# A change to a kernel

A Trainium2 kernel in Tile. Each change is traced through the code before it is run; then its result is given, and at the end why.

## The inputs

From the reference program:

~~~python
D_MODEL = 1024
BATCH = 1
SEQ = 256
DEPTH = 2
D_MIX = D_MODEL
HEAD_DIM = 64
DIFF_HEADS = D_MIX // 256
DIFF_QK_DIM = HEAD_DIM
DIFF_V_DIM = 2 * HEAD_DIM
DSA_HEADS = D_MIX // 256
DSA_DIM = HEAD_DIM
IDX_HEADS = D_MIX // 128
IDX_DIM = HEAD_DIM
FOX_HEADS = D_MIX // 256
FOX_DIM = HEAD_DIM
DIFF_WIDTH = DIFF_HEADS * DIFF_V_DIM
DSA_WIDTH = DSA_HEADS * DSA_DIM
FOX_WIDTH = FOX_HEADS * FOX_DIM
DSA_TOPK_MAX = 256
Q_BLOCK = 128
ROPE_THETA = 10000.0
LN_EPS = 1e-5
SUBLN_EPS = 1e-5
NEG_INF = -1e30
DEEPNORM_ALPHA = (2 * DEPTH) ** 0.25
DEEPNORM_BETA = (8 * DEPTH) ** -0.25
IDX_WEIGHT_SCALE = (IDX_HEADS * IDX_DIM) ** -0.5
VALUE_COLS = ('diff_v', 'dsa_v', 'fox_v')
IN_WIDTH = sum(n for _, n in IN_SPLITS)
CTX_LEN = 256
GRID_W = 64
EPS = 1e-6
D_CONV = 512
CONV_WIDTH = 31
GLA_HEADS = 4
GLA_DK = 64
GLA_DV = 128
GLA_QK = GLA_HEADS * GLA_DK
GLA_V = GLA_HEADS * GLA_DV
GLA_RANK = 16
GLA_GATE_NORM = 16.0
GLA_CHUNK = 64
ATT_HEADS = 8
ATT_KV_HEADS = 2
ATT_HD = 64
def setup_inputs(seed=0):
    out = dict(first_inputs(seed))
    for name, value in second_inputs(seed + 1).items():
        if name != "x":
            out[name + "_2"] = value
    return out
def setup_inputs(seed=0):
    import zlib
    import numpy as np
    out = dict(_drawn_inputs(seed))
    spreads = {}
    factors = {'b_f': 64.0,
     'lam_q1': 4.398,
     'lam_k1': 4.757,
     'lam_q2': 5.287,
     'g_subln': 8.0,
     'norm_g_2': 8.0,
     'b_mod_2': 6.679,
     'b_in_2': 8.0,
     'conv_dw_b_2': 8.0,
     'conv_ln_g_2': 8.0,
     'conv_ln_b_2': 8.0,
     'gla_b_gate_2': 8.0,
     'gla_norm_g_2': 8.0,
     'q_norm_g_2': 8.0,
     'k_norm_g_2': 8.0}
    for name, (base, spread) in spreads.items():
        noise = np.random.default_rng([zlib.crc32(name.encode()), seed]).standard_normal(out[name].shape)
        drawn = base * np.exp(spread * noise) if base else spread * noise
        out[name] = jnp.asarray(drawn.astype(out[name].dtype))
    for name, factor in factors.items():
        out[name] = (out[name] * factor).astype(out[name].dtype)
    return out
~~~

## The kernel

This version passes the check below. Parts that the changes do not touch are left out, as marked.

~~~python
import itertools
import math
from contextlib import ExitStack
import numpy as np
import concourse.bass as bass
import concourse.tile as tile
from concourse import mybir
from concourse._compat import with_exitstack
F32 = mybir.dt.float32
F32R = mybir.dt.float32r
BF = mybir.dt.bfloat16
I32 = mybir.dt.int32
# ... lines 13 to 67 left out
class Ctx:
    pass
class WStream:
# ... lines 71 to 79 left out
    def _dma(self):
# ... lines 81 to 84 left out
        t = g.sp.tile([128, kk * n], F32, name=f'wr_{key}', tag='wraw', bufs=g.RAW)
        self.last = self.loads[key] = g.nc.sync.dma_start(t, src[off:off + 128 * kk * n].rearrange("(p n) -> p n", p=128))
# ... lines 87 to 95 left out
        wh = g.sp.tile([128, kk * n], F32R, name=f'wh_{key}', tag='wh', bufs=g.WB)
# ... lines 97 to 147 left out
    nc.scalar.activation(hi, src, AF.Copy if scalar_ap is None else AF.Identity, scale=sc)
# ... lines 149 to 153 left out
def block1(g, l, xTh, xTl, xtok, W, last, pre_out=lambda: None, hold=None, each=None):
# ... lines 155 to 160 left out
        ps = [pp.tile([128, 512], F32, name=f'g{l}{key}{tb}', tag='gm', bufs=g.GM) for tb in range(2)]
# ... lines 162 to 175 left out
    def rope(ps, c0, nh, dst, tb, name):
        src = ps[:, c0:c0 + 64 * nh].rearrange("p (h d) -> p h d", d=64)
        cos, sin = g.rope1[:, tb, 0, :], g.rope1[:, tb, 1, :]
        t = g.t2([128, 8, 64], name + 'rt')
# ... lines 180 to 197 left out
    def post_a(ps, tb):
        ra = g.t2([128, 8, 64], f'ra{l}{tb}')
# ... lines 200 to 203 left out
        pt = pp.tile([128, 3, 128], F32, name=f'at{l}{tb}', tag='at', bufs=g.AT)
# ... lines 205 to 210 left out
    def post_rope(ps, tb, dst, nm):
        r = g.t2([128, 8, 64], f'{nm}{l}{tb}')
        rope(ps, 0, 8, r, tb, f'{nm}{l}{tb}')
        transp(r.rearrange("p h d -> p (h d)"), 4, dst[:, :, tbs[tb]], f'{nm}{l}{tb}', 0.125 if nm == 'dq' else 1.0)
    def idx_scores(tb):
        K = 128 * (tb + 1)
        acc = g.t2([128, 2, 256], f'ia{l}{tb}')
# ... lines 218 to 222 left out
            two = [pp.tile([128, hpb, K], F32, name=f'is{l}{tb}{o + p}', tag='at', bufs=g.AT) for p in range(2)]
# ... lines 224 to 228 left out
        for hs, ps in banks:
            rl = g.t2([128, hpb, K], f'ir{l}{tb}{hs[0]}')
# ... lines 231 to 243 left out
        wk = g.t2([128, 2, 256], f'wk{l}{tb}')
# ... lines 245 to 255 left out
    def attend(tb, nh, first, score, v_of, width, name, out):
# ... lines 257 to 261 left out
        banks = [pp.tile([128, n, K], F32, name=f'{name}s{p}', tag='at', bufs=g.AT) for p in range(2)]
# ... lines 263 to 268 left out
        for hs, ps in zip(heads, banks):
            h0 = hs[0]
            nb = neg_max(g, ps, n, f'{name}{h0}')
            e = g.te([128, n, K], f'{name}e{h0}')
            for j, h in enumerate(hs):
                last = nc.scalar.activation(e[:, j, :], ps[:, j, :], AF.Exp, bias=nb[:, j:j + 1],
                                            accum_out=sums[:, h:h + 1])
            es.append(e)
        for p in range(2):
            pT = pp.tile([128, n, nk, 128], F32, name=f'{name}t{p}', tag='at', bufs=g.AT)
            for j in range(n):
                for b in range(nk):
                    t = nc.tensor.transpose(pT[:, j, b, :], es[p][:, j, tbs[b]], idf)
                    if last is not None:
                        g.wait(t, last)
                        last = None
# ... lines 285 to 288 left out
        for hs, eT in zip(heads, eTs):
            for j, h in enumerate(hs):
                for b in range(nk):
                    for i in range(2):
                        r = slice(64 * i, 64 * i + 64)
                        m = nc.tensor.matmul(po[r, h, :], eT[:, j, b, r], v_of(h, b), start=b == 0, stop=b == nk - 1)
                        if copied is not None:
                            g.wait(m, copied)
# ... lines 297 to 322 left out
    def scalars():
        lam = P('lam')
        ls = sp.tile([128, 2], F32, name=f'ls{l}', tag='ls', bufs=1)
        scr = g.t2([128, 64], f'lscr{l}')
# ... lines 327 to 337 left out
    def diff(tb, nlam):
        K, nk = 128 * (tb + 1), tb + 1
        po = pp.tile([128, 4, 128], F32, name=f'dfo{l}{tb}', tag='at', bufs=g.AT)
# ... lines 341 to 343 left out
        for h0 in range(0, 4, hpg):
            es, nbs = [], []
            banks = [pp.tile([128, hpg, K], F32, name=f'df{l}{tb}{h0}{m}', tag='at', bufs=g.AT) for m in range(2)]
# ... lines 347 to 352 left out
            for m in range(2):
                ps = banks[m]
                nb = neg_max(g, ps, hpg, f'df{l}{tb}{h0}{m}')
                e = g.te([128, hpg, K], f'dfe{l}{tb}{h0}{m}')
# ... lines 357 to 362 left out
            pT = pp.tile([128, hpg, nk, 128], F32, name=f'dft{l}{tb}{h0}', tag='at', bufs=g.AT)
            for j in range(hpg):
# ... lines 365 to 367 left out
                last = nc.vector.scalar_tensor_tensor(es[0][:, j, :], es[1][:, j, :], c, es[0][:, j, :], op0=OP.mult,
                                                      op1=OP.add)
            for j in range(hpg):
                for b in range(nk):
                    t = nc.tensor.transpose(pT[:, j, b, :], es[0][:, j, tbs[b]], idf)
                    if last is not None:
                        g.wait(t, last)
                        last = None
# ... lines 376 to 383 left out
        sq = g.t2([128, 128], f'dsq{l}{tb}')
# ... lines 385 to 411 left out
        ps = pp.tile([4, 256], F32, name=f'fc{l}', tag='at', bufs=g.AT)
# ... lines 413 to 446 left out
            ps = pp.tile([128, 512], F32, name=f'gF{l}{i}', tag='gm', bufs=g.GM)
# ... lines 448 to 450 left out
    def silu(c, ps, tb):
        tg = g.t2([128, 512], f'tg{l}{c}{tb}')
# ... lines 453 to 457 left out
        pt = pp.tile([128, 4, 128], F32, name=f'mt{l}{c}{tb}', tag='at', bufs=g.AT)
# ... lines 459 to 474 left out
        I=lambda: gemm('I', 512, lambda ps, tb: silu(1, ps, tb)),
# ... lines 476 to 488 left out
    if last:
# ... lines 490 to 497 left out
    g.after(nc.sync.dma_start(lrow, g.lnrow(l)), W.loads.get(f'{l}O00', W.last))
    lrow = [lrow[:, 0:1024], lrow[:, 1024:2048]]
    s2 = [sp.tile([128, 2], F32, name=f's2{l}{tb}', tag='s2', bufs=2) for tb in range(2)]
    def norm(tb):
        y = mixed[:, tb, :]
        nm = sp.tile([128, 1], F32, name=f'nm{l}{tb}', tag='nm', bufs=2)
        nc.vector.tensor_scalar(nm, s2[tb][:, 0:1], s2[tb][:, 1:2], -1.0 / 1024, op0=OP.add, op1=OP.mult)
        sq = g.t2([128, 1024], f'lsq{l}{tb}', BF)
# ... lines 506 to 508 left out
        nc.vector.scalar_tensor_tensor(t, y, nm, lrow[0], op0=OP.add, op1=OP.mult)
        r = rsqrt(g, ss, 1, 1.0 / 1024, 1e-5, f'ln{l}{tb}')
        for c in range(2):
            cs = slice(512 * c, 512 * c + 512)
            nc.vector.scalar_tensor_tensor(y[:, cs], t[:, cs], r, lrow[1][:, cs], op0=OP.mult, op1=OP.add)
            if not last:
# ... lines 515 to 525 left out
    def flip(y, tb, c, nm='y'):
        pt = pp.tile([128, 4, 128], F32, name=f'{nm}t{l}{tb}{c}', tag='at', bufs=g.AT)
# ... lines 528 to 540 left out
    pss = [pp.tile([128, 512], F32, name=f'go{l}{tb}0', tag='gm', bufs=g.GM) for tb in range(2)]
# ... lines 542 to 547 left out
        ps = pp.tile([128, 512], F32, name=f'go{l}{tb}1', tag='gm', bufs=g.GM)
# ... lines 549 to 552 left out
    if last:
# ... lines 554 to 614 left out
        ps = pp.tile([128, 256], F32, name=f'mod{l}{s}', tag='gm', bufs=g.GM)
# ... lines 616 to 624 left out
        pt = pp.tile([128, 2, 4, 2], F32, name=f'modt{l}{s}', tag='at', bufs=g.AT)
# ... lines 626 to 636 left out
def norm_prep(g, l, seqs, hT, a, n):
    nc, sp, pp = g.nc, g.sp, g.pp
    nm = f'np{l}{seqs[0][1]}{a}'
# ... lines 640 to 642 left out
    for j, (sT, w) in enumerate(seqs):
        pr = g.t2([128, 2, 256], f'{nm}pr{j}')
        for i in range(8 // nk):
            q = g.t2([128, nk, n], f'{nm}q{j}{i}')
# ... lines 647 to 664 left out
    for j, (sT, w) in enumerate(seqs):
        ts = slice(256 * w + a, 256 * w + a + n)
        for k in range(0, 8, nk):
            x = g.t2([128, nk, n], f'{nm}x{j}{k}')
# ... lines 669 to 677 left out
def block2(g, l, hT, res_of, W, out=None, then=lambda x: None):
# ... lines 679 to 686 left out
    t2 = lambda nm, w=512, dt=F32: g.t2([128, w], f'{nm}_{l}', dt)
# ... lines 688 to 691 left out
        wh, wl = W.get(f'{l}{key}')
        n = ts.stop - ts.start
        ps = pp.tile([128, 512], F32, name=f'f{l}{key}', tag='gm', bufs=g.GM)
# ... lines 695 to 698 left out
        ps = {tb: pp.tile([128, 512], F32, name=f't{l}{key}{tb}', tag='gm', bufs=g.GM) for tb in tbs}
# ... lines 700 to 714 left out
    def row(nm, n, parts=128):
        t = sp.tile([parts, n], F32, name=f'{nm}_{l}', tag='row', bufs=g.ROW)
        g.after(nc.sync.dma_start(t, g.rowsrc[nm](l)), W.last)
# ... lines 718 to 729 left out
    def qk_sq(src, nh, ss, nm):
        sq = t2(nm + 'sq', 64 * nh)
        nc.scalar.activation(sq, src, AF.Square)
        nc.vector.tensor_reduce(ss, sq.rearrange("p (h d) -> p h d", d=64), axis=AX.X, op=OP.add)
    def rope2(x, nh, tb, which, nm):
        cos, sin = g.rope2[l][:, which, 0, tb], g.rope2[l][:, which, 1, tb]
        t = t2(nm + 'rt', 64 * nh)
# ... lines 737 to 749 left out
    def post_k(ps, tb):
        kl = t2(f'kb{tb}', 224)
# ... lines 752 to 758 left out
        pt = pp.tile([96, 128], F32, name=f'lrt{l}{tb}', tag='at', bufs=g.AT)
# ... lines 760 to 772 left out
        pt = pp.tile([128, 128], F32, name=f'akt{l}{tb}', tag='at', bufs=g.AT)
# ... lines 774 to 780 left out
    def post_q(ps, tb):
        qb = t2(f'qb{tb}')
# ... lines 783 to 793 left out
    aoT = k8('aoT', [128, 4, NT])
    if full:
        tm('AKV', 3, (0, 1), 288, post_k)
        tm('AQ', 4, (0, 1), 512, post_q)
        tm('AKV', 3, (2, 3), 288, post_k, seq=full)
        tm('BQ', 4, (2, 3), 512, post_q, seq=full)
    else:
        tm('AQ', 4, (2, 3), 512, post_q)
        tm('AKV', 3, (2, 3), 288, post_k)
        tm('AKV', 3, (0, 1), 288, post_k)
    NS = NT // 256
    upad, ucv = [], []
    for i in range(4):
        pv = fm(f'Va{i}')
        pg = fm(f'Vb{i}')
        up = sp.tile([128, NS, 286], F32, name=f'up{l}{i}', tag='up', bufs=g.UP)
        upad.append(up)
        nc.gpsimd.memset(up[:, :, 0:15], 0.0)
        nc.gpsimd.memset(up[:, :, 271:286], 0.0)
        tg = tgt(f'vt{i}')
        nc.scalar.activation(tg, pg, AF.Tanh, scale=0.5, bias=hb[:, blk('glu', i)])
        mid = up[:, :, 15:271]
        nc.scalar.activation(mid, pv.rearrange("p (s t) -> p s t", t=256), AF.Identity, scale=0.5, bias=hb[:, blk('val', i)])
        nc.vector.scalar_tensor_tensor(mid, tg.rearrange("p (s t) -> p s t", t=256), 1.0, mid, op0=OP.add, op1=OP.mult)
    dw = g.dw[l]
    def conv_taps():
        for i in range(4):
            ucv.append(sp.tile([128, NT], F32, name=f'ucv{l}{i}', tag='up', bufs=g.UP))
            o = ucv[i].rearrange("p (s t) -> p s t", t=256)
            for j in range(31):
                src = upad[i][:, :, j:j + 256]
                if j == 0:
                    yield nc.vector.tensor_scalar(o, src, dw[:, i, 0:1], g.dwb[l][:, i:i + 1], op0=OP.mult, op1=OP.add)
                else:
                    yield nc.vector.scalar_tensor_tensor(o, src, dw[:, i, j:j + 1], o, op0=OP.mult, op1=OP.add)
    taps = conv_taps()
    def some_taps(n, anchor):
        for _ in range(n):
            t = next(taps, None)
            if t is not None:
                g.after(t, anchor)
    def scores(tb, kv):
        nm = f'at{l}{tb}{kv}'
        K = 256 if tb < 2 else 512
        q = qtok[:, tb - TB[0]].rearrange("p (h d) -> p h d", d=64)
        qd = g.t2([128, 4, 2, 64], nm + 'qd')
        nc.scalar.copy(qd, q[:, 4 * kv:4 * kv + 4, None, :].to_broadcast([128, 4, 2, 64]))
        pq = pp.tile([128, 4, 128], F32, name=nm + 'q', tag='at', bufs=g.AT)
        for h in range(4):
            nc.tensor.transpose(pq[:, h, :], qd[:, h].rearrange("p a d -> p (a d)"), idf)
        q1 = g.tq([128, 4, 128], nm + 'q1', F32R)
        q2 = g.tq([128, 4, 128], nm + 'q2', F32R)
        nc.scalar.copy(q1, pq)
        nc.vector.tensor_sub(q2[0:64], pq[0:64], q1[0:64].bitcast(F32))
        nc.gpsimd.memset(q2[64:128].bitcast(F32), 0.0)
        mx = sp.tile([128, 4], F32, name=nm + 'mx', tag='mx', bufs=6)
        yield q1, q2
        n = 512 // K
        for h in range(0, 4, n):
            ps = pp.tile([128, n, K], F32, name=f'{nm}s{h}', tag='at', bufs=g.AT)
            for j in range(n):
                nc.tensor.matmul(ps[:, j, :], q1[:, h + j, :], k12[:, 0, kv, 0:K], start=True, stop=False)
                nc.tensor.matmul(ps[:, j, :], q2[:, h + j, :], k12[:, 1, kv, 0:K], start=False, stop=True)
            nc.vector.tensor_reduce(mx[:, h:h + n], ps, axis=AX.X, op=OP.max)
            if h + n < 4:
                yield
        ms = sp.tile([128, 2, 4], F32R, name=nm + 'ms', tag='nb', bufs=6)
        nc.vector.tensor_scalar(ms[:, 0], mx, -1.0, None, op0=OP.mult)
        nc.vector.scalar_tensor_tensor(ms[:, 1], mx, -1.0, ms[:, 0].bitcast(F32), op0=OP.mult, op1=OP.subtract)
        pm = pp.tile([8, 128], F32, name=nm + 'mt', tag='at', bufs=g.AT)
        nc.tensor.transpose(pm, ms.bitcast(F32).rearrange("p a h -> p (a h)"), idf)
        some_taps(TAPS[l], nc.vector.tensor_mul(q2[64:72], pm[:, None, :].to_broadcast([8, 4, 128]),
                                                g.hm[0:8, :, None].to_broadcast([8, 4, 128])))
        yield
    def weigh(tb, kv, q1, q2):
        nm = f'at{l}{tb}{kv}'
        nk = 2 if tb < 2 else 4
        es = []
        for b in range(nk):
            bs = slice(128 * b, 128 * b + 128)
# ... lines 874 to 880 stand in the diff
                yield
        po = pp.tile([128, 4, 66], F32, name=nm + 'po', tag='at', bufs=g.AT)
        for b, e in enumerate(es):
            for h in range(4):
                for i in range(2):
                    r = slice(64 * i, 64 * i + 64)
                    m = nc.tensor.matmul(po[r, h, 0:65], e[:, h, r], av2[:, b, kv, 0:65], start=b == 0 and h == 0,
# ... lines 888 to 894 stand in the diff
        o = t2(nm + 'o', 256)
        nc.vector.tensor_mul(o.rearrange("p (h d) -> p h d", d=64), po[:, :, 0:64], rc.to_broadcast([128, 4, 64]))
        pt = pp.tile([128, 2, 128], F32, name=nm + 'ot', tag='at', bufs=g.AT)
        for i in range(2):
            nc.tensor.transpose(pt[:, i, :], o[:, 128 * i:128 * i + 128], idf)
        c = 128 * tb - T0
        nc.scalar.activation(aoT[:, 2 * kv:2 * kv + 2, c:c + 128], pt, AF.Copy, scale=0.5)
        yield
    prev = iter(())
    for tb, kv in [(tb, kv) for tb in TB for kv in range(2)]:
        nxt = scores(tb, kv)
        qs = next(nxt)
        for st in range(4):
            next(prev, None)
            next(nxt, None)
        prev = weigh(tb, kv, *qs)
    for _ in prev:
        pass
    qkT = k8('qkT', [128, 4, 512])
    for mb in range(2):
        ps = fm(f'GK{mb}', ts=slice(0, 512))
        nc.scalar.activation(qkT[:, 2 + mb, :], ps, AF.Identity, bias=b_all[:, blk('gk', mb)])
    for mb in range(2):
        ps = fm(f'GQ{mb}')
        nc.scalar.activation(qkT[:, mb, tks], ps, AF.Identity, scale=0.125, bias=g.bq8[l][:, mb:mb + 1])
    gv = k8('gv', [128, 4, 512])
    for t in ((0, 1), (2, 3)):
        tm('GV', 4, t, 512, lambda ps, tb: nc.vector.tensor_add(gv[:, tb, :], ps, gvb), seq=t[0] == 0)
    st2 = g.t2([128, 2, 2, 128], f'sts{l}')
    sts = [st2[:, d] for d in range(2)]
    w3 = g.tq([98, 512], f'w3{l}', F32R)
    nc.scalar.copy(w3, wup)
    nc.vector.scalar_tensor_tensor(w3[64:98], wup[64:98], g.zc[64:98, 0:1], w3[64:98].bitcast(F32), op0=OP.mult,
                                   op1=OP.subtract)
    def gla(part):
        need_o = full or part == 1
        tsl = slice(256 * part, 256 * part + 256)
        gw = k8(f'gw{part}', [128, 2048]) if part else gw0
        of = gw[:, 0:1024].rearrange("p (t h e) -> p t h e", t=2, h=4)
        qs, kis, befores = [], [], []
        la = [t2(f'la{part}{tb}') for tb in range(2)]
        me, zs = [t2(f'me{part}{tb}') for tb in range(2)], []
        for tb in range(2):
            z = pp.tile([128, 512], F32, name=f'z{l}{part}{tb}', tag='at', bufs=g.AT)
            c = 256 * part + 128 * tb
            nc.tensor.matmul(z, lrT[:, c:c + 128], w3, start=True, stop=True)
            nc.scalar.activation(me[tb], z, AF.Abs)
            zs.append(z)
            ex = nc.scalar.activation(me[tb], me[tb], AF.Exp, scale=-1.0)
        for tb in range(2):
            ln = nc.scalar.activation(me[tb], me[tb], AF.Ln, bias=1.0)
            g.after(ln, ex)
            nc.vector.scalar_tensor_tensor(la[tb], zs[tb], 0.0, me[tb], op0=OP.min, op1=OP.subtract)
        for d in range(2):
            nm = f'gl{l}{part}{d}'
            cum = pp.tile([128, 2, 256], F32, name=nm + 'cum', tag='at', bufs=g.AT)
            for pr in range(2):
                for tb in range(2):
                    c0 = 256 * d + 128 * pr
                    nc.tensor.matmul(cum[:, pr, 128 * tb:128 * tb + 128], la[tb][:, c0:c0 + 128], g.gmask[:, d, :],
                                     start=True, stop=True)
            last = sp.tile([128, 2, 4], F32, name=nm + 'last', tag='glast', bufs=2)
            cum4 = cum.rearrange("p r (c t) -> p r c t", t=64)
            nc.vector.tensor_copy(last, cum4[:, :, :, 0 if d else 63])
            dec = sp.tile([128, 2, 4], F32, name=nm + 'dec', tag='gdec', bufs=2)
            nc.scalar.activation(dec, last, AF.Exp, scale=1.0 / 16)
            r3 = lambda t: t.rearrange("p (r t) -> p r t", r=2)
            ks = t2(nm + 'ks')
            nc.vector.tensor_sub(ks.rearrange("p (r c t) -> p r c t", r=2, c=4),
                                 last[:, :, :, None].to_broadcast([128, 2, 4, 64]), cum4)
            nc.scalar.activation(ks, ks, AF.Exp, scale=1.0 / 16)
            nc.vector.tensor_mul(r3(ks), r3(ks), qkT[:, 2:4, tsl])
            if need_o:
                qi, ki = r3(t2(nm + 'qi')), r3(t2(nm + 'ki'))
                nc.scalar.activation(qi, cum, AF.Exp, scale=1.0 / 16)
                nc.scalar.activation(ki, cum, AF.Exp, scale=-1.0 / 16)
                nc.vector.tensor_mul(qi, qi, qkT[:, 0:2, tsl])
                nc.vector.tensor_mul(ki, ki, qkT[:, 2:4, tsl])
            pt = pp.tile([128, 2, 2, 128], F32, name=nm + 'ktp', tag='at', bufs=g.AT)
            for tb in range(2):
                for pr in range(2):
                    nc.tensor.transpose(pt[:, tb, pr, :], r3(ks)[:, pr, 128 * tb:128 * tb + 128], idf)
            kt = t2(nm + 'kt').rearrange("p (a b c) -> p a b c", a=2, b=2)
            nc.scalar.copy(kt, pt)
            pc = [pp.tile([128, 2, 2, 128], F32, name=f'{nm}c{par}', tag='at', bufs=g.AT) for par in range(2)]
# ... lines 980 to 1006 left out
        nm = f'gl{l}{part}'
        am = []
        pas = [pp.tile([128, 2, 4, 64], F32, name=f'{nm}a{hf}', tag='at', bufs=g.AT) for hf in range(2)]
# ... lines 1010 to 1019 left out
        for hf in range(2):
            pa = pas[hf]
            a, b = [t2(f'{nm}am{hf}{d}').rearrange("p (a c t) -> p a c t", a=4, c=2) for d in range(2)]
# ... lines 1023 to 1027 left out
        pos = [pp.tile([128, 2, 2, 128], F32, name=f'{nm}o{hf}', tag='at', bufs=g.AT) for hf in range(2)]
# ... lines 1029 to 1047 left out
        nm = f'gn{l}{part}'
        ss = sp.tile([128, 8], F32, name=nm + 'ss', tag='gss', bufs=2)
        sq = t2(nm + 'sq', 128)
# ... lines 1051 to 1055 left out
            pt = pp.tile([128, 4, 128], F32, name=f'{nm}t{tb}', tag='at', bufs=g.AT)
# ... lines 1057 to 1087 left out
    def merge(bi, o, i, sg, y, ntaps):
        wh, wl = W.get(f'{l}{o}{i}')
        for mb in range(2):
            f = 2 * i + mb
            a = acc[f // 4][:, f % 4, :]
            py = pp.tile([128, 512], F32, name=f'y{o}{l}{f}', tag='gm', bufs=g.GM)
# ... lines 1094 to 1096 left out
            if bi == 0:
                last = nc.vector.scalar_tensor_tensor(a, sg[mb], 1.0, py[:, :NT], op0=OP.add, op1=OP.mult)
            else:
                nc.vector.scalar_tensor_tensor(sg[mb], sg[mb], 1.0, py[:, :NT], op0=OP.add, op1=OP.mult)
                last = nc.vector.tensor_add(a, a, sg[mb])
            some_taps(ntaps, last)
# ... lines 1103 to 1111 left out
    def conv_finish():
        for _ in taps:
            pass
        ns = []
        for tb in range(NT // 128):
            pt = pp.tile([128, 4, 128], F32, name=f'cvt{l}{tb}', tag='at', bufs=g.AT)
# ... lines 1118 to 1124 left out
            n = t2(f'cvn{tb}')
            nc.vector.tensor_scalar(n, pt.rearrange("p f t -> p (f t)"), mv[:, 0:1], y, op0=OP.subtract, op1=OP.mult)
            ns.append(n)
        for f in range(4):
            pt = pp.tile([128, NT], F32, name=f'cvb{l}{f}', tag='at', bufs=g.AT)
            for tb in range(NT // 128):
                nc.tensor.transpose(pt[:, 128 * tb:128 * tb + 128], ns[tb][:, 128 * f:128 * f + 128], idf)
            tz = t2(f'cvz{f}', NT)
# ... lines 1133 to 1188 left out
            ps = pp.tile([128, 512], F32, name=f'p{key}{l}{f}', tag='gm', bufs=g.GM)
# ... lines 1190 to 1223 left out
    same = (i[:, None] // 64) == (i[None, :] // 64)
    gm = np.concatenate([le & same, le.T & same], axis=1)
# ... lines 1226 to 1288 left out
    for nm, w in lst:
# ... lines 1290 to 1294 left out
def setup(ctx, tc, ins):
# ... lines 1296 to 1299 left out
    g.pp = ctx.enter_context(tc.tile_pool(name="psum", bufs=4, space=PSUM))
    sp = g.sp = ctx.enter_context(tc.tile_pool(name="act", bufs=1))
    g.GM, g.AT, g.RAW, g.WB, g.ROW, g.K8, g.T2, g.UP, g.TE, g.TQ = KN
    g.k8 = lambda shape, name, dt=F32: sp.tile(shape, dt, name=name, tag='k8', bufs=g.K8)
    g.te = lambda shape, name, dt=F32: sp.tile(shape, dt, name=name, tag='te', bufs=g.TE)
    g.tq = lambda shape, name, dt=F32: sp.tile(shape, dt, name=name, tag='tq', bufs=g.TQ)
    g.t2 = lambda shape, name, dt=F32: sp.tile(shape, dt, name=name, tag='t2', bufs=g.T2)
# ... lines 1307 to 1309 left out
    g.wait = lambda a, b: tc.add_manual_dep(a.ins, b.ins.name, sync, reason="both in one go")
    g.after = lambda a, b: tc.add_manual_dep(a.ins, b.ins.name, nosync, reason="one engine, this order")
# ... lines 1312 to 1322 left out
    def load(nm, lst, more=0):
# ... lines 1324 to 1346 left out
def setup_mod(g, ins, W):
# ... lines 1348 to 1350 left out
    if W.loads:
        g.after(d, W.last)
# ... lines 1353 to 1392 left out
def rope2_tables(g, l):
    nc = g.nc
    r = g.t2([128, 2, 2, 2, 64], f'rope2_{l}')
# ... lines 1396 to 1416 left out
def load_xtok(g, ins, W):
    xtok = g.k8([128, 2, 1024], 'xtok0')
    g.after(g.nc.sync.dma_start(xtok, ins['xtok'].rearrange("(t p) d -> p t d", p=128)), W.last)
# ... lines 1420 to 1425 left out
    for w, nm, kk in (('wc', 'oc', 4), ('wg', 'og', 4), ('wa', 'oa', 4), ('wo', 'o', 8)):
# ... lines 1427 to 1429 left out
def program(ctx, tc, ins, out, parts=(1, 2)):
# ... lines 1431 to 1440 left out
    for l in range(2):
        t2 = tables2(ins, l)
        o = [t2[f'{l}{k}'] for k in order2(l)]
# ... lines 1444 to 1458 left out
    def loaded(src, nm, key=None):
        t = g.k8([128, 8, 256], nm)
        d = nc.sync.dma_start(t, src.rearrange("p (k t) -> p k t", k=8))
        if key is not None:
            g.after(d, W.loads.get(key, W.last))
# ... lines 1464 to 1472 left out
    def x_prep(tb, c, pt):
        x = g.t2([128, 4, 128], f'npx{tb}{c}')
# ... lines 1475 to 1511 left out
def kernel(**inputs):
# ... lines 1513 to 1517 left out
    ins = {k[3:-5]: nc.dram_tensor(k, a.shape, mybir.dt.from_np(a.dtype), kind="ExternalInput").ap()
# ... lines 1519 to 1525 left out
~~~

## The check

Each version is built for the chip and then run in the instruction-level simulator with its race detector on. The run must end, and the outputs must be finite and agree with the reference within bounds. A version can fail by a data race, a semaphore race, a deadlock, NaN or inf, wrong values, a read of memory that it has not written, or a refusal by the build. The simulator fills memory that was never written with NaN and refuses most reads of bytes that still belong to an earlier tile. Tile gives a tile its slot at its first write; tiles of one tag take their slots in the order in which the code first writes them, while other ready work may be reordered; a deadlock over slots is found when the kernel is built.

## Change 1, to the kernel above

~~~diff
--- before.py
+++ after.py
@@ -874,7 +874,7 @@
             pe = pp.tile([128, 4, 128], F32, name=f'{nm}e{b}', tag='at', bufs=g.AT)
             nc.tensor.matmul(pe, k12[:, 0, kv, bs], q1, start=True, stop=False)
             mm = nc.tensor.matmul(pe, k12[:, 1, kv, bs], q2, start=False, stop=True)
-            e = g.te([128, 4, 128], f'{nm}x{b}')
+            e = (g.te if b < 2 else g.t2)([128, 4, 128], f'{nm}x{b}')
             last = nc.scalar.activation(e, pe, AF.Exp)
             es.append(e)
             if b < nk - 1:
@@ -888,7 +888,7 @@
                                          stop=b == nk - 1, skip_group_check=True)
                     if last is not None:
                         g.after(m, mm)
-                        pass
+                        g.wait(m, last)
                         last = None
         rc = sp.tile([128, 4, 1], F32, name=nm + 'rc', tag='rc', bufs=4)
         nc.vector.reciprocal(rc, po[:, :, 64:65])
~~~

### Trace

1. Hunk 1 alters the pool tag of the exponent tile `e` in `weigh`. For `b < 2` it stays on tag `te`; for `b` 2 and 3 it goes to tag `t2`. Shape [128, 4, 128] and the name are unchanged. Hunk 2 replaces `pass` by `g.wait(m, last)`, a synchronising edge from the last `Exp` on ScalarE to the first `po` matmul on TensorE. It touches no memory.

2. Legality of the new tile. `g.te` and `g.t2` are both `lambda shape, name, dt=F32: sp.tile(...)`, differing only in tag and count. The call goes to `g.t2`, not to the local `t2 = lambda nm, w=512, dt=F32`, so the argument order (shape, name) fits. The tile remains fp32 SBUF, written by ScalarE from PSUM and read as the stationary operand `e[:, h, r]`. Nothing changes in the operands.

3. Does the `t2` slot grow? The new tile is 4 x 128 x 4 = 2048 bytes per partition. Tag `t2` already holds `g.t2([128, 8, 64], ...)`, which is 512 x 4 = 2048 bytes, and `g.t2([128, 1024], ..., BF)`, also 2048. The slot keeps its size, and the number of slots is `g.T2`. No space is added.

4. The trips of `weigh`. For `tb < 2`, `nk = 2`: b = 0, 1, both on `te`, as before. For `tb` 2 or 3, `nk = 4`: e0 and e1 on `te`, e2 and e3 on `t2`. The names `...x0` to `...x3` stay distinct. `es.append(e)` keeps all four, and `for b, e in enumerate(es)` reads each under its own index, so e2 meets `av2[:, 2, kv, ...]` as before.

5. Which `t2` writes fall between e2 and its last read? The driver runs `qs = next(nxt)`, which writes `qd` and reads it by four transposes, then four rounds of `next(prev)`, `next(nxt)`. With `nk = 4`, round 0 makes e0, round 1 e1, round 2 e2, and round 3 e3, then every `po` matmul, `o` and the store to `aoT`. The rounds of `scores` after its first yield take `at`, `mx` and `nb` tiles and conv taps on `up` tiles, none on `t2`. The order on the tag is therefore qd, e2, e3, o, then the next qd.

6. Can that order lock? The first `o` write needs `rc`, which comes from `po`, by which time e2 and e3 have been read and can be released. The peak from this stretch is e2 and e3, plus `qd`, whose readers precede them in code. The value of `T2` sits in `KN`, left out. The passing `gla` gives a lower bound: `la` and `me` are four tiles made together while `st2` is also live, since `la[tb]` is computed from `me[tb]` with both `me` tiles written before the first `la`. At the first `Ln` all of `me[0]`, `me[1]` and `st2` are needed, and both `la` then stay live while `ks`, `qi`, `ki` and `kt` are formed: st2, la0, la1, ks, qi, ki is six at once. Two or three tiles therefore fit. `st2` itself is first written after the attention loop, so it holds no slot here.

7. Do longer-lived `t2` tiles span the attention? The printed `t2` tiles before it are scratch: `rt`, `kl`, `qb`, `sq`. `qtok`, `k12` and `av2` are allocated in left-out lines; nothing printed puts them on `t2`, and that point stays unseen.

8. Does `g.wait(m, last)` form a cycle? At `m` with b = h = i = 0, `last` is the `Exp` of b = nk - 1. That `Exp` needs `pe` finished by `mm`, and `g.after(m, mm)` already orders `m` behind `mm` on TensorE. The `Exp` otherwise needs its slot. With `nk = 4`, all four exponent tiles must now exist before the first `po` matmul, so no early `po` matmul can free e0 for e3. Is there room? On `te` only two are needed at once, and `attend` keeps a pair of `te` tiles in `es` (`diff` too), so `TE` is at least 2. On `t2` step 6 covers the other two. Their earlier occupants are read by earlier code. The edge closes no loop.

9. Could the wait starve PSUM? `po` is first written by `m`, after the pe tiles in tag order. The `Exp` that `m` awaits reads the last `pe` and thereby frees slots; it does not need `po`. No later `at` tile is written ahead of `po`, so none can take its place.

10. Does the edge disturb the data order? Tile still tracks the reads of e1 to e3 by the matmuls; the new edge is extra and in the direction of the data. `last = None` afterwards keeps it to one per call.

11. Weighing: values, dtypes and sizes are unchanged, and no race follows. The riskiest new access is e3 on `t2` behind a full wait on all exponents; it closes by the `gla` tiles that already need more `t2` slots at once. What remains is an unseen long-lived `t2` tile, which would show as a slot deadlock. The forecast is a pass.

Verdict before the run: it passes the check (chance of passing: 90 in 100).

### Result

The version passed the check. It also gave the right result on a Trainium2 chip.

## Why change 1 passed

A near version deadlocked:

~~~text
DeadlockException: Deadlock detected!
Tile at120x2_9450 (needed by I-9451, InstActivation from kernel.py::878) is waiting for a slot of tag 'te' of pool 'act' (bufs=2); all of that tag's slots are held by at120x0_9432, at120x1_9441.
Tile t1GV0_9953 (needed by I-9991, InstMatmult from kernel.py::122) is waiting for a slot of tag 'gm' of pool 'psum' (bufs=5); all of that tag's slots are held by f1GK0_9842, f1GK1_9870, f1GQ0_9898, f1GQ1_9926, mod12_9825.
Tile wh_1ag1_10114 (needed by I-10116, InstTensorCopy from kernel.py::98) is waiting for a slot of tag 'wh' of pool 'act' (bufs=5); all of that tag's slots are held by wh_1GV0_9957, wh_1GV1_9967, wh_1GV2_9977, wh_1GV3_9987, wh_1ag0_10015.
[cut]
~~~

From that version to this one:

~~~diff
--- before.py
+++ after.py
@@ -875,5 +875,5 @@
             nc.tensor.matmul(pe, k12[:, 0, kv, bs], q1, start=True, stop=False)
             mm = nc.tensor.matmul(pe, k12[:, 1, kv, bs], q2, start=False, stop=True)
-            e = g.te([128, 4, 128], f'{nm}x{b}')
+            e = (g.te if b < 2 else g.t2)([128, 4, 128], f'{nm}x{b}')
             last = nc.scalar.activation(e, pe, AF.Exp)
             es.append(e)
@@ -888,6 +888,6 @@
                                          stop=b == nk - 1, skip_group_check=True)
                     if last is not None:
-                        pass
-                        (g.wait(m, last) if l == 1 else None)
+                        g.after(m, mm)
+                        g.wait(m, last)
                         last = None
         rc = sp.tile([128, 4, 1], F32, name=nm + 'rc', tag='rc', bufs=4)
~~~

The wait is the dangerous line: `g.wait(m, last)` holds the first `po` matmul until the Exp of block `nk - 1`. For `tb` 2 or 3, `nk = 4`, so four exponent tiles must be live before any can be released.

The near version had the same wait for `l == 1` but put all four tiles on `te`. Its message states `bufs=2` for `te`, with at120x2_9450 waiting for a slot held by at120x0_9432 and at120x1_9441. The name decodes as `l` 1, `tb` 2, `kv` 0. Those two tiles are released only after the `po` matmuls read them, and the first of those matmuls waits on the Exp of x3, which comes after x2. The loop is closed. The other waiting tiles in the message are likely knock-on.

Here `e = (g.te if b < 2 else g.t2)([128, 4, 128], f'{nm}x{b}')` leaves x0 and x1 on the two `te` slots and moves x2 and x3 to `t2`. All four Exps can finish, the wait is met, and the matmuls release the tiles. The kernel before the change kept four tiles on `te` safely because it had `pass` in place of the wait: block 0's matmuls could free x0 early. That a slot is taken at first write comes from the check's text; that it is freed only after every access to the tile is how Tile releases a tile; the count of two comes from the message.

The trace in hindsight. Step 8 decided it: four exponents before the first `po` matmul, two per tag. The message confirms two `te` slots, matching its bound from `attend`.

Step 6 is false in "At the first `Ln` all of `me[0]`, `me[1]` and `st2` are needed": no printed line writes `st2` before that `Ln`, and a slot comes at first write, so two are certain there. The claim before it, four `la` and `me` tiles together while `st2` is live, falls too, since `me[0]` may be released before `la[1]` is written. Its "six at once" is therefore not shown; the printed lines prove three, when the first `la` is written with both `me` live. Two for e2 and e3 still fit.

Steps 6 and 7 rested on left-out lines: `KN`, and the tags of `qtok`, `k12` and `av2`. Step 7's list of printed `t2` tiles is also incomplete: `rope2_tables` takes one too, and its uses are left out. The pass settles the doubt about a long-lived `t2` tile locking the build.

To carry over. When a change makes the first consumer wait for the last producer of a loop, count how many tiles must then be live together and compare that, tag by tag, with `bufs`; spreading them over two tags is safe only if the second tag has slots that are free at that point or can be released without waiting for that consumer.
